# A change to a kernel

A Trainium2 kernel in Tile. Each change is traced through the code before it is run; then its result is given, and at the end why.

## The inputs

From the reference program:

~~~python
D_MODEL = 1024
BATCH = 1
SEQ = 1024
DEPTH = 1
GM_WIDTH = D_MODEL
GM_GROUPS = 8
GM_GROUP_DIM = GM_WIDTH // GM_GROUPS
GM_CHUNK = 128
SSM_D_INNER = 2 * D_MODEL
SSM_HEAD_DIM = 64
SSM_HEADS = SSM_D_INNER // SSM_HEAD_DIM
SSM_GROUPS = 8
SSM_HEADS_PER_GROUP = SSM_HEADS // SSM_GROUPS
SSM_STATE = 128
SSM_CONV = 4
SSM_CHUNK = 128
SSM_CONV_DIM = SSM_D_INNER + 2 * SSM_GROUPS * SSM_STATE
N_BRANCH = 2
SPLITS = (
    GM_WIDTH,
    2 * GM_WIDTH,
    3 * GM_WIDTH,
    3 * GM_WIDTH + SSM_D_INNER,
    3 * GM_WIDTH + SSM_D_INNER + SSM_CONV_DIM,
    3 * GM_WIDTH + SSM_D_INNER + SSM_CONV_DIM + SSM_HEADS,
    3 * GM_WIDTH + SSM_D_INNER + SSM_CONV_DIM + SSM_HEADS + D_MODEL,
)
N_IN = 3 * GM_WIDTH + SSM_D_INNER + SSM_CONV_DIM + SSM_HEADS + N_BRANCH * D_MODEL
EPS = 1e-6
kernel_name = "hybrid_gmlp_ssd_gated_merge"
_drawn_inputs = setup_inputs
def setup_inputs(seed: int = 0) -> dict:
    key = jax.random.key(seed)
    ks = jax.random.split(key, 24)
    nrm = jax.random.normal
    L, D = DEPTH, D_MODEL
    dt0 = jnp.exp(jax.random.uniform(ks[10], (L, SSM_HEADS), minval=np.log(1e-3), maxval=np.log(1e-1)))
    return {
        "x": nrm(ks[0], (BATCH, SEQ, D), jnp.float32),
        "c": nrm(ks[1], (BATCH, D), jnp.float32),
        "ada_w": nrm(ks[2], (L, D, 3 * D), jnp.float32) * D ** -0.5,
        "ada_b": 0.01 * nrm(ks[3], (L, 3 * D), jnp.float32),
        "norm_w": 1.0 + 0.1 * nrm(ks[4], (L, D), jnp.float32),
        "w_in": nrm(ks[5], (L, D, N_IN), jnp.float32) * D ** -0.5,
        "gm_ln_w": 1.0 + 0.1 * nrm(ks[6], (L, GM_WIDTH), jnp.float32),
        "gm_ln_b": 0.01 * nrm(ks[7], (L, GM_WIDTH), jnp.float32),
        "gm_ws": nrm(ks[8], (L, GM_GROUPS, GM_CHUNK, GM_CHUNK), jnp.float32) * GM_CHUNK ** -0.5,
        "gm_bs": 1.0 + 0.1 * nrm(ks[9], (L, GM_GROUPS, GM_CHUNK), jnp.float32),
        "conv_w": nrm(ks[11], (L, SSM_CONV, SSM_CONV_DIM), jnp.float32) * SSM_CONV ** -0.5,
        "conv_b": 0.01 * nrm(ks[12], (L, SSM_CONV_DIM), jnp.float32),
        "dt_bias": dt0 + jnp.log(-jnp.expm1(-dt0)),
        "a_log": jnp.log(jax.random.uniform(ks[13], (L, SSM_HEADS), minval=1.0, maxval=16.0)),
        "d_skip": 1.0 + 0.1 * nrm(ks[14], (L, SSM_HEADS), jnp.float32),
        "ssm_norm_w": 1.0 + 0.1 * nrm(ks[15], (L, SSM_D_INNER), jnp.float32),
        "w_proj_a": nrm(ks[16], (L, GM_WIDTH, D), jnp.float32) * GM_WIDTH ** -0.5,
        "w_proj_b": nrm(ks[17], (L, SSM_D_INNER, D), jnp.float32) * SSM_D_INNER ** -0.5,
        "w_out": nrm(ks[18], (L, D, D), jnp.float32) * D ** -0.5,
        "final_norm_w": 1.0 + 0.1 * nrm(ks[19], (D,), jnp.float32),
    }
def setup_inputs(seed=0):
    import zlib
    import numpy as np
    out = dict(_drawn_inputs(seed))
    spreads = {}
    factors = {'ada_b': 5.493,
     'gm_ln_w': 3.422,
     'gm_ln_b': 39.527,
     'conv_b': 24.003,
     'd_skip': 20.294,
     'gm_bs': 2.72}
    for name, (base, spread) in spreads.items():
        noise = np.random.default_rng([zlib.crc32(name.encode()), seed]).standard_normal(out[name].shape)
        drawn = base * np.exp(spread * noise) if base else spread * noise
        out[name] = __import__('jax').numpy.asarray(drawn.astype(out[name].dtype))
    for name, factor in factors.items():
        out[name] = (out[name] * factor).astype(out[name].dtype)
    return out
~~~

## The kernel

This version passes the check below. Parts that the changes do not touch are left out, as marked.

~~~python
from contextlib import ExitStack, nullcontext
import concourse.bass as bass
import concourse.tile as tile
from concourse import mybir
from concourse._compat import with_exitstack
from concourse.masks import make_identity
F32 = mybir.dt.float32
F32R = mybir.dt.float32r
I32 = mybir.dt.int32
AF = mybir.ActivationFunctionType
ALU = mybir.AluOpType
PSUM = bass.MemoryType.PSUM
DRAM = bass.MemoryType.DRAM
P = 128
D = 1024
S = 1024
KT = D // P
NCH = S // P
NG = 8
HPG = 4
NH = 32
HD = 64
EPS = 1e-6
COL_U, COL_V, COL_ZG = 0, 1024, 2048
COL_Z = 3072
COL_XBC = 5120
COL_DT = 9216
COL_GA, COL_GB = 9248, 10272
@with_exitstack
def hybrid_kernel(
    ctx: ExitStack,
    tc: tile.TileContext,
    x, c, ada_w, ada_b, norm_w, w_in, gm_ln_w, gm_ln_b, gm_ws, gm_bs, conv_w, conv_b,
    dt_bias, a_log, d_skip, ssm_norm_w, w_proj_a, w_proj_b, w_out, final_norm_w,
    out,
):
    nc = tc.nc
    V, A, G, PE = nc.vector, nc.scalar, nc.gpsimd, nc.tensor
    ctx.enter_context(nc.allow_non_contiguous_dma(reason="small parameter vectors"))
    x, out = x[0], out[0]
# ... lines 41 to 47 stand in the diff
    gate_d = dram.tile([1, D], F32, name="gate_d", tag="gate_d")
    th_d = dram.tile([2 * D, S], F32, name="th_d", tag="th_d")
    const = ctx.enter_context(tc.tile_pool(name="const", bufs=1))
    wtp = ctx.enter_context(tc.tile_pool(name="wtp", bufs=2))
    psum = ctx.enter_context(tc.tile_pool(name="psum", bufs=2, space=PSUM))
    def pj_tile(name):
        return psum.tile([P, 1024], F32, name=name, tag="pj", bufs=2)
    def tr_tile(name):
        return psum.tile([P, 512], F32, name=name, tag="tr", bufs=1)
    def cs_tile(name):
        return psum.tile([P, 512], F32, name=name, tag="cs", bufs=1)
    def y_tile(name):
        return psum.tile([P, 512], F32, name=name, tag="y", bufs=2)
    def cst(shape, name, dt=F32):
        return const.tile(shape, dt, name=name, tag=name)
    ident = cst([P, P], "ident")
    make_identity(nc, ident)
    ones = cst([P, P], "ones")
    G.memset(ones, 1.0)
# ... lines 67 to 74 stand in the diff
        for _ in range(3):
            V.tensor_mul(tmp, dst, dst)
            V.scalar_tensor_tensor(tmp, tmp, -0.5, v, op0=ALU.mult, op1=ALU.mult)
            V.scalar_tensor_tensor(dst, tmp, 1.5, dst, op0=ALU.add, op1=ALU.mult)
    def mm3(acc, l, r, first, last):
        (lh, ll), (rh, rl) = l, r
        PE.matmul(acc, lh, rh, start=first, stop=False)
        PE.matmul(acc, lh, rl, start=False, stop=False)
        PE.matmul(acc, ll, rh, start=False, stop=last)
    def f32(t):
        return t.bitcast(F32)
    def load(dst, src, pin=False):
        ins = nc.sync.dma_start(dst, src)
        if pin:
            tc.keep_in_program_order(ins)
    def load_w(src, k0, nk, col, name, pin=False):
        raw = wtp.tile([P, 1024], F32, name=f"r_{name}", tag="wraw", bufs=2)
        hi = wtp.tile([P, 1024], F32R, name=f"h_{name}", tag="whi", bufs=3)
        lo = wtp.tile([P, 1024], F32R, name=f"l_{name}", tag="wlo", bufs=3)
        v = [t[:, : nk * P].rearrange("p (k c) -> p k c", k=nk) for t in (raw, hi, lo)]
        load(v[0], src[k0 * P : (k0 + nk) * P, col : col + P].rearrange("(k p) c -> p k c", p=P), pin)
        A.copy(v[1], v[0])
        G.tensor_sub(v[2], v[0], f32(v[1]))
        return v[1], v[2]
    par = cst([P, P], "par")
    par2 = cst([P, P], "par2")
    cwt = cst([P, P], "cwt")
# ... lines 102 to 108 stand in the diff
    snw = par2[:, 32:48]
    lnw = par2[:, 48:56]
# ... lines 111 to 117 stand in the diff
    for k in range(KT):
        for hs_, nm in ((hhi, "hhi"), (hlo, "hlo")):
            hs_.append([hp.tile([P, 512], F32R, name=f"{nm}{k}_{h}", tag=f"{nm}{k}_{h}") for h in range(2)])
    with tc.tile_pool(name="p0", bufs=1, reuse_waits="tile") as p0:
        xt = [p0.tile([P, D], F32, name=f"x{t}", tag=f"x{t}") for t in range(NCH)]
# ... lines 123 to 125 left out
        for src, n in [(c, 8), (norm_w, 8), (ada_b, 24)]:
            load(pk[0][at : at + n, :], src[0].rearrange("(r q) -> r q", q=P), pin=True)
# ... lines 128 to 132 left out
        for k in range(KT):
# ... lines 134 to 142 left out
            for tag, dt, b in (("wraw", F32, 2), ("whi", F32R, 3), ("wlo", F32R, 3)):
                w = wtp.tile([P, 1024], dt, name=f"{tag}0_{k}", tag=tag, bufs=b)
                v.append(w[:, : NW * P])
            raw, hi, lo = v
            load(raw, w_in[k * P : (k + 1) * P, COL_GA : COL_GA + NW * P], pin=True)
            A.copy(hi, raw)
            G.tensor_sub(lo, raw, f32(hi))
            wk.append((hi, lo))
            if k == 0:
                load_x(range(4, NCH))
        V.memset(pkb[:, 0], 0.0)
        at = 0
        for src, n in [(conv_b, 32), (ssm_norm_w, 16), (gm_ln_w, 8), (gm_ln_b, 8)]:
            load(pkb[at : at + n, 0], src[0].rearrange("(r q) -> r q", q=P), pin=True)
            at += n
# ... lines 158 to 164 stand in the diff
        V.tensor_scalar_add(par[:, 24:32], par[:, 24:32], 1.0)
        A.activation(sc, par[:, 0:8], AF.Tanh, scale=0.5)
        V.scalar_tensor_tensor(sc, sc, 1.0, par[:, 0:8], op0=ALU.add, op1=ALU.mult)
        V.tensor_scalar_mul(sc, sc, 0.5)
        def chain(k):
            acc = p0.tile([P, 2, P], F32, name=f"acc{k}", tag="acc", bufs=3)
            if k:
                t = p0.tile([P, 2, P], F32, name=f"acct{k}", tag="acct", bufs=2)
                for i in range(NP):
                    o = t if i else acc
                    G.tensor_mul(o, aw[k][:, i], sc[:, i : i + 1].unsqueeze(2).to_broadcast([P, 2, P]))
                    if i:
                        G.tensor_add(acc, acc, t)
# ... lines 178 to 184 left out
        ssq = p0.tile([P, NCH], F32, name="ssq", tag="ssq")
# ... lines 186 to 196 left out
        accs = []
        for i in range(2):
            pt = pj_tile(f"p_f{i}")
# ... lines 200 to 212 left out
        def transposes(k):
            for h in range(2):
                px = tr_tile(f"px{k}_{h}")
# ... lines 216 to 223 left out
        def rows_of_h(k):
            md = mds[k]
            for h in range(2):
                xT, hh, hl = xTs[k, h], hhi[k][h], hlo[k][h]
# ... lines 228 to 230 left out
        def first_products(k):
            wh, wl = wk[k]
            for h in range(2):
                hh, hl = hhi[k][h], hlo[k][h]
                for i in range(NW):
                    for lw, r in ((wh, hh), (wl, hh), (wh, hl)):
                        PE.matmul(accs[i][h], lw[:, i * P : (i + 1) * P], r,
                                  start=(k == 0 and lw is wh and r is hh), stop=(k == KT - 1 and r is hl))
# ... lines 239 to 241 left out
        for k in range(KT):
            if k + 1 < KT:
                with tc.high_priority():
                    transposes(k + 1)
                    modulation(k + 1)
# ... lines 247 to 258 stand in the diff
            rh, rl = rows(k)
            for lw, r in ((wh, rh), (wh, rl), (wl, rh)):
                for h in range(2):
# ... lines 262 to 268 stand in the diff
            if k % 2:
                yield
    def tblock(src, col, name, rows, k0=0, nk=KT, pin=False, last=False):
        got = []
        for _ in tblock_units(src, col, name, rows, k0, nk, got.append, pin, last):
            pass
        return got[0]
    def hrows(k):
        return hhi[k], hlo[k]
    with tc.tile_pool(name="p1", bufs=1, reuse_waits="tile") as p1:
        def n4(name, dt=F32):
            return p1.tile([P, 1024], dt, name=name, tag="n4", bufs=10)
        def raw4(name):
            return p1.tile([P, 1024], F32, name=name, tag="nraw", bufs=2)
        def vz(name):
            return p1.tile([P, 1024], F32, name=name, tag="vz", bufs=8)
        def small(name, tag=None):
            return p1.tile([P, NCH * NH], F32, name=name, tag=tag or name)
        def nblock(parts, name, pin=False):
            w = sum(n for _, n in parts)
# ... lines 289 to 295 stand in the diff
                for col, n in parts:
                    load(
# ... lines 298 to 309 stand in the diff
            for k in range(KT):
                for j in range(2):
                    t = 2 * tp + j
                    ts_ = slice(t % 4 * P, (t % 4 + 1) * P)
                    mm3(ps[:, j * 512 : j * 512 + w],
# ... lines 315 to 344 stand in the diff
            V.tensor_copy((par2, cwt)[i], pp[:, i * P : (i + 1) * P])
        V.tensor_scalar_mul(snw, snw, 0.5)
        def dt_factors():
            n = NCH * NH
            e, q, pl = sp_e, sp_q, sp_p
            V.scalar_tensor_tensor(e, dtr, -1.0, dtr, op0=ALU.mult, op1=ALU.max)
            A.activation(e, e, AF.Exp, scale=-1.0)
            V.tensor_scalar_add(q, e, 2.0)
            V.reciprocal(q, q)
            V.tensor_mul(e, e, q)
            V.tensor_mul(q, e, e)
            V.tensor_scalar_mul(pl, q, 1.0 / 19)
            for m in (17, 15, 13, 11, 9, 7, 5, 3):
                V.scalar_tensor_tensor(pl, pl, 1.0 / m, q, op0=ALU.add, op1=ALU.mult)
            V.scalar_tensor_tensor(pl, pl, 1.0, e, op0=ALU.add, op1=ALU.mult)
            V.tensor_scalar(dtr, dtr, 0.0, 0.5, op0=ALU.max, op1=ALU.mult)
            V.tensor_add(dth, dtr, pl)
            A.activation(abc, abc, AF.Exp)
            V.tensor_scalar_mul(abc, abc, -2.0)
            V.tensor_mul(adt.rearrange("p (a b) -> p a b", a=NCH), dth.rearrange("p (a b) -> p a b", a=NCH),
                         abc.unsqueeze(1).to_broadcast([P, NCH, NH]))
# ... lines 366 to 389 stand in the diff
            for q in range(2):
                pw = tr_tile(f"pw{q}")
                for i in range(4):
                    PE.transpose(pw[:, i * P : (i + 1) * P], wsn[:, q * 4 + i, :], ident)
                V.tensor_copy(wst[:, q * 4 : q * 4 + 4, :], pw.rearrange("p (a b) -> p a b", a=4))
            for q in range(2):
                pr = cs_tile(f"prs{q}")
                PE.matmul(pr, ones, wst[:, q * 4 : q * 4 + 4, :].rearrange("p a b -> p (a b)"), start=True, stop=True)
                for i in range(4):
                    g = q * 4 + i
                    gs = slice(g * P, (g + 1) * P)
                    V.scalar_tensor_tensor(bsb[:, gs], pr[:, i * P : (i + 1) * P], lnb[:, g : g + 1], bsb[:, gs],
# ... lines 402 to 415 stand in the diff
                    ns = slice(n * 512, (n + 1) * 512)
                    PE.matmul(pg, ones, gacc[:, ns], start=True, stop=True)
# ... lines 418 to 434 stand in the diff
        for b in range(2):
# ... lines 436 to 441 stand in the diff
                    V.bn_stats(bst[:, t, b, :], vs)
                    if b:
                        V.bn_aggr(mv[:, t, :], bst[:, t])
                if b:
                    vv = p1.tile([P, 3, 2], F32, name=f"vv{tp}", tag="vv", bufs=2)
                    V.tensor_scalar_add(vv[:, 0, :], mv[:, 2 * tp : 2 * tp + 2, 1], EPS)
                    rsqrt(vv[:, 1, :], vv[:, 0, :], vv[:, 2, :])
                    for t in (2 * tp, 2 * tp + 1):
                        V.tensor_scalar(vn[t], vn[t], mv[:, t, 0:1], vv[:, 1, t % 2 : t % 2 + 1],
                                        op0=ALU.subtract, op1=ALU.mult)
        def mix(g, ug):
            ya = n4(f"ya{g}")
            gs = slice(g * P, (g + 1) * P)
# ... lines 455 to 465 left out
        for g in range(NG):
            ps = tblock(w_in, COL_U + g * P, f"u{g}", hrows, pin=True)
            ug = n4(f"ug{g}")
            A.activation(ug, ps, AF.Gelu_apprx_tanh)
            ps = tblock(w_in, COL_ZG + g * P, f"zg{g}", hrows, pin=True)
            tz = n4(f"tz{g}")
            A.activation(tz, ps, AF.Tanh, scale=0.5)
            V.scalar_tensor_tensor(tz, tz, 1.0, ps, op0=ALU.add, op1=ALU.mult)
            V.scalar_tensor_tensor(ug, tz, 0.5, ug, op0=ALU.mult, op1=ALU.mult)
            ugs.append(ug)
            if g:
                mix(g - 1, ugs[g - 1])
        mix(NG - 1, ugs[NG - 1])
    with tc.tile_pool(name="p2y", bufs=2, reuse_waits="tile") as p2y, \
# ... lines 480 to 486 stand in the diff
                                           op0=ALU.mult, op1=ALU.add)
                th = p2y.tile([P, S], F32, name=f"th_{name}", tag="th", bufs=2)
# ... lines 489 to 511 stand in the diff
            def prep(self, s):
                g, t = self.g, self.t
                nm = f"{g}_{s}"
                dcy = p2.tile([P, HPG, 2, P], F32, name=f"dcy{nm}", tag="dcy")
# ... lines 516 to 601 stand in the diff
                    else:
# ... lines 603 to 628 stand in the diff
        def fillers():
            gi = NW
            for g in range(NG):
                if g < NG - 1:
                    for _ in groups[g + 1].blocks():
                        yield g
                for _ in range(gates[g]):
                    for _ in gate_block(gi):
                        yield g
                    gi += 1
        fill = fillers()
        drawn = [0] * NG
        def draw(g, n):
            while drawn[g] < n:
                w = next(fill, None)
                if w is None:
                    return
                drawn[w] += 1
        for _ in groups[0].blocks():
# ... lines 648 to 666 stand in the diff
                with tc.high_priority():
                    groups[g].post(1)
            draw(g, units)
    hpool.__exit__(None, None, None)
    with tc.tile_pool(name="p4", bufs=1, reuse_waits="tile") as p4:
        def mtile(name, dt=F32):
            return p4.tile([P, S], dt, name=name, tag="m", bufs=17)
        def y8(name, odd):
            return p4.tile([P, S], F32R, name=name, tag="y9" if odd else "y8", bufs=8)
        passes = [(ya_d, w_proj_a, 0, q * 4) for q in range(2)]
        passes += [(yb_d, w_proj_b, 8, q * 4) for q in range(4)]
# ... lines 678 to 683 stand in the diff
            return p4.tile([P, S], F32, name=f"tg{pn}_{dd}", tag="tg", bufs=3)
# ... lines 685 to 700 stand in the diff
                wl = y8(f"wol{k}", k >= 4)
                A.copy(wh, wr)
                V.tensor_sub(wl, wr, f32(wh))
                wo.append((wh, wl))
# ... lines 705 to 707 left out
        ths.append(tg_tile(0, 0))
        for pn, (src, wsrc, th0, k0) in enumerate(passes):
            yhl = nxt
            for dd in range(KT):
                th = ths.pop() if ths else tg_tile(pn, dd)
                ps = tblock(wsrc, dd * P, f"m{pn}_{dd}", lambda k: halves(yhl[k]), k0, 4, pin=pn > 0 or dd > 2,
                            last=pn == 0 and 0 < dd < 3)
# ... lines 715 to 746 left out
        def out_product(ps, t, k, cs, ordered=False):
# ... lines 748 to 764 left out
            sq = p4.tile([P, 4], F32, name=f"sq{t}", tag="sq", bufs=2)
# ... lines 766 to 797 left out
def kernel(**inputs):
# ... lines 799 to 805 left out
    for name in _INS:
        a = _np.ascontiguousarray(inputs[name])
        arrays[f"in_{name}_dram"] = a
        args.append(nc.dram_tensor(f"in_{name}_dram", a.shape, _mybir.dt.from_np(a.dtype), kind="ExternalInput").ap())
    for i, (shape, dtype) in enumerate(_OUTS):
        dt = _mybir.dt.from_np(_np.dtype(dtype))
        args.append(nc.dram_tensor(f"out_{i}_dram", shape, dt, kind="ExternalOutput").ap())
# ... lines 813 to 817 left out
~~~

## The check

Each version is built for the chip and then run in the instruction-level simulator with its race detector on. The run must end, and the outputs must be finite and agree with the reference within bounds. A version can fail by a data race, a semaphore race, a deadlock, NaN or inf, wrong values, a read of memory that it has not written, or a refusal by the build. The simulator fills memory that was never written with NaN and refuses most reads of bytes that still belong to an earlier tile. Tile gives a tile its slot at its first write; tiles of one tag take their slots in the order in which the code first writes them, while other ready work may be reordered; a deadlock over slots is found when the kernel is built.

## Change 1, to the kernel above

~~~diff
--- before.py
+++ after.py
@@ -41,7 +41,8 @@
     ada_w, w_in, gm_ws, gm_bs = ada_w[0], w_in[0], gm_ws[0], gm_bs[0]
     w_proj_a, w_proj_b, w_out = w_proj_a[0], w_proj_b[0], w_out[0]
     dram = ctx.enter_context(tc.tile_pool(name="dram", bufs=1, space=DRAM))
-    sz_d = dram.tile([S, 2048], F32, name="sz_d", tag="sz_d")
+    ea_d = dram.tile([NH, S], F32, name="ea_d", tag="ea_d")
+    rs_d = dram.tile([NG, S], F32, name="rs_d", tag="rs_d")
     acs_d = dram.tile([NH, S], F32, name="acs_d", tag="acs_d")
     ya_d = dram.tile([D, S], F32, name="ya_d", tag="ya_d")
     yb_d = dram.tile([2 * D, S], F32, name="yb_d", tag="yb_d")
@@ -67,8 +68,8 @@
     tri = cst([P, P], "tri")
     G.affine_select(out=tri, in_=ones, compare_op=ALU.is_ge, fill=0.0, base=0,
                     pattern=[[1, P]], channel_multiplier=-1)
-    cmask = cst([P, P], "cmask")
-    G.tensor_scalar_mul(cmask, tri, 0.25)
+    nhalf = cst([P, NCH], "nhalf")
+    V.memset(nhalf, -0.5)
     def rsqrt(dst, v, tmp):
         V.tensor_scalar(dst.bitcast(I32), v.bitcast(I32), -0.5, float(0x5F3759DF),
                         op0=ALU.mult, op1=ALU.add)
@@ -102,7 +103,7 @@
     pkb = cst([P, 2, P], "pkb")
     dtb = cst([P, NH], "dtb")
     abc = cst([P, NH], "abc")
-    dsk = cst([P, NH], "dsk")
+    dskt = cst([P, 16], "dskt")
     sc = cst([P, KT], "sc")
     conv_wt = cwt.rearrange("p (k i) -> p k i", k=4)
     conv_bt = par2[:, 0:32]
@@ -111,7 +112,6 @@
     lnb = par2[:, 56:64]
     NW = 3
     NP = 2
-    NB = 1
     hpool = tc.tile_pool(name="hpool", bufs=1)
     hp = hpool.__enter__()
     hhi, hlo = [], []
@@ -158,7 +158,9 @@
         load(pkb[:, 1], conv_w[0].rearrange("k (i q) -> (k i) q", q=P), pin=True)
         load(dtb, dt_bias.to_broadcast([P, NH]), pin=True)
         load(abc, a_log.to_broadcast([P, NH]), pin=True)
-        load(dsk, d_skip.to_broadcast([P, NH]), pin=True)
+        for hh in range(2):
+            load(dskt[hh * HD : (hh + 1) * HD, :],
+                 d_skip.rearrange("o (i h) -> h o i", h=2)[hh].to_broadcast([HD, 16]), pin=True)
         pp = tr_tile("pp")
         PE.transpose(pp[:, 0:P], pk[0], ident)
         V.tensor_copy(par, pp[:, 0:P])
@@ -247,12 +249,13 @@
                     rows_of_h(k + 1)
             first_products(k)
     dth = cst([P, NCH * NH], "dth")
+    dthq = cst([P, NCH * NH], "dthq")
     dde = cst([P, NCH * NH], "dde")
-    ea4 = cst([P, NCH * NH], "ea4")
-    acs = cst([P, NCH * NH], "acs")
+    nacs = cst([P, NCH * NH], "nacs")
     cd = cst([P, NCH * NH], "cd")
-    V.tensor_scalar_mul(dsk, dsk, 0.5)
-    def tblock_units(src, col, name, rows, k0, nk, done, pin=False, last=False):
+    ssq = cst([P, NG * NCH], "ssq")
+    V.tensor_scalar_mul(dskt, dskt, 0.5)
+    def tblock_units(src, col, name, rows, k0, nk, done, pin=False, last=False, order=False):
         wh, wl = load_w(src, k0, nk, col, name, pin)
         ps = pj_tile(f"p_{name}")
         for k in range(nk):
@@ -262,7 +265,7 @@
                     first = k == 0 and lw is wh and r is rh
                     ins = PE.matmul(ps[:, h * 512 : (h + 1) * 512], lw[:, k, :], r[h],
                                     start=first, stop=(k == nk - 1 and lw is wl))
-                    if last and first:
+                    if order or (last and first):
                         tc.keep_in_program_order(ins)
             if k == nk - 1:
                 done(ps)
@@ -289,7 +292,7 @@
             his, los = [], []
             for k in range(0, KT, 2):
                 v = []
-                for t in (n4(f"nh_{name}_{k}", F32R), n4(f"nl_{name}_{k}", F32R), (vz if name == "b0" and k > 2 else raw4)(f"nr_{name}_{k}")):
+                for t in (n4(f"nh_{name}_{k}", F32R), n4(f"nl_{name}_{k}", F32R), raw4(f"nr_{name}_{k}")):
                     v.append(t[:, : 2 * w].rearrange("p (k c) -> p k c", k=2))
                 hi, lo, raw = v
                 at = 0
@@ -298,12 +301,11 @@
                         raw[:, :, at : at + n],
                         w_in[k * P : (k + 2) * P, col : col + n].rearrange("(k p) c -> p k c", p=P), pin)
                     at += n
-                splits.append(A.copy(hi, raw))
+                A.copy(hi, raw)
                 G.tensor_sub(lo, raw, f32(hi))
                 his += [hi[:, 0, :], hi[:, 1, :]]
                 los += [lo[:, 0, :], lo[:, 1, :]]
             return his, los, w
-        splits = []
         def nproducts(blk, tp, name):
             hi, lo, w = blk
             ps = pj_tile(f"n_{name}_{tp}")
@@ -315,30 +317,25 @@
                         (hhi[k][t // 4][:, ts_], hlo[k][t // 4][:, ts_]), (hi[k], lo[k]),
                         k == 0, k == KT - 1)
             return ps.rearrange("p (j w) -> p j w", j=2)
-        def zpart(ps, lo, w, zc, tp, name):
-            th = vz(f"zt_{name}_{tp}").rearrange("p (j w) -> p j w", j=2)[:, :, :w]
-            A.activation(th, ps[:, :, lo : lo + w], AF.Tanh, scale=0.5)
-            V.scalar_tensor_tensor(th, th, 1.0, ps[:, :, lo : lo + w], op0=ALU.add, op1=ALU.mult)
-            nc.scalar.dma_start(
-                sz_d[2 * tp * P : (2 * tp + 2) * P, zc : zc + w].rearrange("(j p) w -> p j w", p=P), th)
         sgs = [vz(f"sg{i}") for i in range(NW)]
         bsb = p1.tile([P, D], F32, name="bsb", tag="bsb")
         wst = p1.tile([P, NG, P], F32, name="wst", tag="wst")
         gacc = p1.tile([P, D], F32, name="gacc", tag="gacc")
         dtr, sp_e, sp_q, sp_p, adt = [small(n) for n in ("dtr", "sp_e", "sp_q", "sp_p", "adt")]
+        dtt = p1.tile([NH, S], F32, name="dtt", tag="vz", bufs=8)
         with tc.high_priority():
-            blk = nblock([(COL_DT, NH), (COL_Z, 256)], "b0", True)
-        with tc.issue_after(splits[NB].ins):
-            for i in range(NW):
-                for h in range(2):
-                    A.activation(sgs[i][:, h * 512 : (h + 1) * 512], accs[i][h], AF.Tanh, scale=0.5)
-                nc.scalar.dma_start(th_d[i * P : (i + 1) * P, :], sgs[i])
-        dtr3 = dtr.rearrange("p (a b) -> p a b", a=NCH)
-        for tp in range(4):
-            ps = nproducts(blk, tp, "b0")
-            V.tensor_tensor(dtr3[:, 2 * tp : 2 * tp + 2, :], ps[:, :, 0:NH],
-                            dtb.unsqueeze(1).to_broadcast([P, 2, NH]), op=ALU.add)
-            zpart(ps, NH, 256, 0, tp, "b0")
+            pdt = tblock(w_in, COL_DT, "dt", hrows, pin=True)
+        for i in range(NW):
+            for h in range(2):
+                A.activation(sgs[i][:, h * 512 : (h + 1) * 512], accs[i][h], AF.Tanh, scale=0.5)
+            nc.scalar.dma_start(th_d[i * P : (i + 1) * P, :], sgs[i])
+        V.tensor_copy(dtt, pdt[0:NH, :])
+        pt = y_tile("pdtt")
+        for ch in range(NCH):
+            PE.transpose(pt[:, ch * NH : (ch + 1) * NH], dtt[:, ch * P : (ch + 1) * P], ident[0:NH, 0:NH])
+        V.tensor_tensor(dtr.rearrange("p (a b) -> p a b", a=NCH),
+                        pt[:, 0 : NCH * NH].rearrange("p (a b) -> p a b", a=NCH),
+                        dtb.unsqueeze(1).to_broadcast([P, NCH, NH]), op=ALU.add)
         pp = tr_tile("pp1")
         for i in range(2):
             PE.transpose(pp[:, i * P : (i + 1) * P], pkb[:, i], ident)
@@ -366,24 +363,27 @@
             pa = y_tile("pacs")
             PE.matmul(pa[:, 0:n], tri, adt, start=True, stop=True)
             PE.matmul(pa[:, n : 2 * n], ones, adt, start=True, stop=True)
-            V.tensor_copy(acs, pa[:, 0:n])
+            V.tensor_scalar_mul(nacs, pa[:, 0:n], -1.0)
             A.activation(cd, pa[:, n : 2 * n], AF.Exp)
-            V.tensor_sub(dde, pa[:, n : 2 * n], acs)
+            V.tensor_add(dde, pa[:, n : 2 * n], nacs)
             A.activation(dde, dde, AF.Exp)
             V.tensor_mul(dde, dde, dth)
-            A.activation(ea4, acs, AF.Exp)
-            V.tensor_scalar_mul(ea4, ea4, 0.25)
-            act = p1.tile([NH, S], F32, name="act", tag="vz", bufs=8)
+            V.tensor_scalar_mul(dthq, dth, 0.25)
+            act = p1.tile([NH, S], F32, name="act", tag="n4", bufs=10)
+            eact = p1.tile([NH, S], F32, name="eact", tag="n4", bufs=10)
             for q in range(2):
                 pt = y_tile(f"pact{q}")
                 for i in range(4):
                     ch = q * 4 + i
-                    PE.transpose(pt[0:NH, i * P : (i + 1) * P], acs[:, ch * NH : (ch + 1) * NH], ident)
-                V.tensor_copy(act[:, q * 512 : (q + 1) * 512], pt[0:NH, :])
+                    PE.transpose(pt[0:NH, i * P : (i + 1) * P], nacs[:, ch * NH : (ch + 1) * NH], ident)
+                V.tensor_scalar_mul(act[:, q * 512 : (q + 1) * 512], pt[0:NH, :], -1.0)
             nc.scalar.dma_start(acs_d, act)
+            A.activation(eact, act, AF.Exp)
+            V.tensor_scalar_mul(eact, eact, 0.25)
+            nc.scalar.dma_start(ea_d, eact)
         def mix_weights():
             load(bsb, gm_bs.rearrange("g t -> (g t)").unsqueeze(0).to_broadcast([P, D]))
-            wsn = vz("wsn").rearrange("p (g s) -> p g s", g=NG)
+            wsn = n4("wsn").rearrange("p (g s) -> p g s", g=NG)
             load(wsn, gm_ws.rearrange("g t s -> t g s"))
             G.affine_select(out=wsn, in_=wsn, compare_op=ALU.is_ge, fill=0.0, base=0,
                             pattern=[[0, NG], [-1, P]], channel_multiplier=1)
@@ -402,14 +402,14 @@
                                            op0=ALU.mult, op1=ALU.add)
         def gate_part(ks):
             for k in ks:
-                w = vz(f"ag{k}")
+                w = n4(f"ag{k}")
                 load(w, ada_w[k * P : (k + 1) * P, 2048:3072])
                 if k == 0:
                     V.tensor_scalar_mul(gacc, w, sc[:, k : k + 1])
                 else:
                     V.scalar_tensor_tensor(gacc, w, sc[:, k : k + 1], gacc, op0=ALU.mult, op1=ALU.add)
             if ks[-1] == KT - 1:
-                gb = p1.tile([P, D], F32, name="gb", tag="vz", bufs=8)
+                gb = n4("gb")
                 load(gb, ada_b[:, 2048:3072].to_broadcast([P, D]))
                 for n in range(2):
                     pg = y_tile(f"pg{n}")
@@ -418,17 +418,6 @@
                     V.tensor_add(gb[:, ns], pg, gb[:, ns])
                 V.tensor_scalar_mul(gb, gb, 0.5)
                 nc.scalar.dma_start(gate_d, gb[0:1, :])
-        for b, (zc, w) in enumerate([(256, 512), (768, 512), (1280, 512), (1792, 256)]):
-            blk = nblock([(COL_Z + zc, w)], f"z{b}")
-            for tp in range(4):
-                ps = nproducts(blk, tp, f"z{b}")
-                zpart(ps, 0, w, zc, tp, f"z{b}")
-                if b == 0 and tp == 0:
-                    dt_factors()
-                if b == 1 and tp == 0:
-                    mix_weights()
-                if b == 2:
-                    gate_part([2 * tp, 2 * tp + 1])
         vn = [vz(f"vn{t}") for t in range(NCH)]
         mv = p1.tile([P, NCH, 2], F32, name="mv", tag="mv")
         bst = p1.tile([P, NCH, 2, 6], F32, name="bst", tag="bst")
@@ -436,6 +425,12 @@
             blk = nblock([(COL_V + b * 512, 512)], f"v{b}")
             for tp in range(4):
                 ps = nproducts(blk, tp, f"v{b}")
+                if b == 0 and tp == 0:
+                    dt_factors()
+                if b == 0 and tp == 2:
+                    mix_weights()
+                if b == 1:
+                    gate_part([2 * tp, 2 * tp + 1])
                 for t in (2 * tp, 2 * tp + 1):
                     vs = vn[t][:, b * 512 : (b + 1) * 512]
                     A.activation(vs, ps[:, t % 2, :], AF.Gelu_apprx_tanh)
@@ -480,7 +475,7 @@
             tc.tile_pool(name="p2", bufs=2, reuse_waits="tile") as p2:
         def conv_silu(i, name, out_, key):
             def done(ps):
-                ac = p2.tile([P, S], F32, name=f"ac_{name}", tag="ac", bufs=9)
+                ac = p2.tile([P, S], F32, name=f"ac_{name}", tag="ac", bufs=8)
                 A.activation(ac, ps, AF.Identity, scale=conv_wt[:, 3, i : i + 1], bias=conv_bt[:, i : i + 1])
                 for s in (1, 2, 3):
                     V.scalar_tensor_tensor(ac[:, s:], ps[:, : S - s], conv_wt[:, 3 - s, i : i + 1], ac[:, s:],
@@ -489,23 +484,38 @@
                 A.activation(th, ac, AF.Tanh, scale=0.5)
                 V.scalar_tensor_tensor(ac, th, 1.0, ac, op0=ALU.add, op1=ALU.mult)
                 out_[key] = ac
-            return tblock_units(w_in, COL_XBC + i * P, name, hrows, 0, KT, done)
+            return tblock_units(w_in, COL_XBC + i * P, name, hrows, 0, KT, done, order=True)
         def gate_block(i):
             def done(ps):
                 th = p2y.tile([P, S], F32, name=f"sg{i}", tag="th", bufs=2)
                 A.activation(th, ps, AF.Tanh, scale=0.5)
                 nc.scalar.dma_start(th_d[i * P : (i + 1) * P, :], th)
-            return tblock_units(w_in, (COL_GA if i < 8 else COL_GB) + (i % 8) * P, f"g{i}", hrows, 0, KT, done)
+            return tblock_units(w_in, (COL_GA if i < 8 else COL_GB) + (i % 8) * P, f"g{i}", hrows, 0, KT, done,
+                                order=True)
+        def z_block(g, j, out_):
+            def done(ps):
+                th = p2y.tile([P, S], F32, name=f"tz{g}_{j}", tag="th", bufs=2)
+                A.activation(th, ps, AF.Tanh, scale=0.5)
+                if j == 0:
+                    out_["z"] = p2.tile([P, 2, S], F32, name=f"sz{g}", tag="sz", bufs=2)
+                V.scalar_tensor_tensor(out_["z"][:, j], th, 1.0, ps, op0=ALU.add, op1=ALU.mult)
+            return tblock_units(w_in, COL_Z + (2 * g + j) * P, f"z{g}_{j}", hrows, 0, KT, done, order=True)
+        def mm(*a):
+            tc.keep_in_program_order(PE.matmul(*a, start=True, stop=True))
+        def tp(*a):
+            tc.keep_in_program_order(PE.transpose(*a))
         class Group:
             def __init__(self, g):
                 self.g, self.t, self.pre = g, {}, {}
-                self.st, self.yz, self.ssq = None, {}, None
+                self.st, self.yz = None, {}
             def blocks(self):
                 g = self.g
                 yield from conv_silu(24 + g, f"c{g}", self.t, "c")
                 yield from conv_silu(16 + g, f"b{g}", self.t, "b")
                 yield from conv_silu(2 * g, f"x0_{g}", self.t, "x0")
                 yield from conv_silu(2 * g + 1, f"x1_{g}", self.t, "x1")
+                yield from z_block(g, 0, self.t)
+                yield from z_block(g, 1, self.t)
             def fac(self, t, s):
                 g = self.g
                 return t.rearrange("p (c h) -> p c h", h=NH)[:, 2 * s : 2 * s + 2, HPG * g : HPG * (g + 1)]
@@ -516,86 +526,63 @@
                 load(
                     dcy.rearrange("p h i l -> p h (i l)"),
                     acs_d[HPG * g : HPG * (g + 1), s * 256 : (s + 1) * 256].unsqueeze(0).to_broadcast([P, HPG, 256]))
-                sub = self.fac(acs, s)
+                ea = p2.tile([P, 2, 256], F32, name=f"ea{nm}", tag="ea")
+                for j in range(2):
+                    for hh in range(2):
+                        h = HPG * g + 2 * j + hh
+                        load(ea[hh * HD : (hh + 1) * HD, j, :],
+                             ea_d[h : h + 1, s * 256 : (s + 1) * 256].to_broadcast([HD, 256]))
+                d8 = dcy.rearrange("p h i l -> p (h i) l")
+                G.affine_select(out=d8, in_=d8, compare_op=ALU.is_ge, fill=-1e30, base=0,
+                                pattern=[[0, 2 * HPG], [1, P]], channel_multiplier=-1)
+                sub = self.fac(nacs, s)
                 for i in range(2):
                     for h in range(HPG):
-                        V.tensor_scalar(dcy[:, h, i, :], dcy[:, h, i, :], sub[:, i, h : h + 1], 0.0,
-                                        op0=ALU.subtract, op1=ALU.min)
-                A.activation(dcy, dcy, AF.Exp)
+                        A.activation(dcy[:, h, i, :], dcy[:, h, i, :], AF.Exp, bias=sub[:, i, h : h + 1])
                 px = tr_tile(f"px{nm}")
                 pc = cs_tile(f"pc{nm}")
                 for i in range(2):
                     tsl = slice((2 * s + i) * P, (2 * s + i + 1) * P)
-                    PE.matmul(pc[:, i * P : (i + 1) * P], t["b"][:, tsl], t["c"][:, tsl], start=True, stop=True)
-                    PE.transpose(pc[:, 256 + i * P : 256 + (i + 1) * P], t["b"][:, tsl], ident)
-                    PE.transpose(px[:, i * 256 : i * 256 + P], t["x0"][:, tsl], ident)
-                    PE.transpose(px[:, i * 256 + P : i * 256 + 256], t["x1"][:, tsl], ident)
-                cbm = p2.tile([P, 2, P], F32, name=f"cbm{nm}", tag="cbm", bufs=1)
-                V.tensor_mul(cbm, pc[:, 0:256].rearrange("p (i l) -> p i l", i=2),
-                             cmask.unsqueeze(1).to_broadcast([P, 2, P]))
-                bn = []
-                for x_ in "hl":
-                    bn.append(p2.tile([P, 256], F32R, name=f"bn{x_}{nm}", tag=f"bn{x_}"))
-                A.copy(bn[0], pc[:, 256:512])
-                V.tensor_sub(bn[1], pc[:, 256:512], f32(bn[0]))
-                cc = None
-                if True:
-                    c2 = t["c"][:, s * 256 : (s + 1) * 256]
-                    cc = [p2.tile([P, 256], F32R, name=f"cc{x_}{nm}", tag=f"cc{x_}") for x_ in "hl"]
-                    A.copy(cc[0], c2)
-                    G.tensor_sub(cc[1], c2, f32(cc[0]))
+                    mm(pc[:, i * P : (i + 1) * P], t["b"][:, tsl], t["c"][:, tsl])
+                    tp(pc[:, 256 + i * P : 256 + (i + 1) * P], t["b"][:, tsl], ident)
+                    tp(px[:, i * 256 : i * 256 + P], t["x0"][:, tsl], ident)
+                    tp(px[:, i * 256 + P : i * 256 + 256], t["x1"][:, tsl], ident)
+                cb = p2.tile([P, 512], F32, name=f"cb{nm}", tag="cb")
+                A.copy(cb, pc)
+                bn = cb[:, 256:512]
                 xn = p2.tile([P, 512], F32, name=f"xn{nm}", tag="xn")
                 A.copy(xn, px)
                 d3 = dcy.rearrange("p h i l -> p h (i l)")
-                cb3 = cbm.rearrange("p i l -> p (i l)").unsqueeze(1).to_broadcast([P, HPG, 256])
-                V.tensor_mul(d3, d3, cb3)
+                V.tensor_mul(d3, d3, cb[:, 0:256].unsqueeze(1).to_broadcast([P, HPG, 256]))
                 x4 = xn.rearrange("p (i h w) -> p i h w", i=2, h=HPG)
-                res = []
-                dskb = dsk[:, HPG * g : HPG * (g + 1)].unsqueeze(1).to_broadcast([P, 2, HPG])
-                for tag, f in (("xd", self.fac(dth, s)), ("xk", dskb)):
-                    o = p2.tile([P, 512], F32, name=f"{tag}{nm}", tag=tag)
-                    G.tensor_mul(o.rearrange("p (i h w) -> p i h w", i=2, h=HPG), x4,
-                                 f.unsqueeze(3).to_broadcast([P, 2, HPG, HD]))
-                    res.append(o)
+                xd = p2.tile([P, 512], F32, name=f"xd{nm}", tag="xd")
+                G.tensor_mul(xd.rearrange("p (i h w) -> p i h w", i=2, h=HPG), x4,
+                             self.fac(dthq, s).unsqueeze(3).to_broadcast([P, 2, HPG, HD]))
                 ne = 1 if s == 3 else 2
-                xe = [p2.tile([P, 512], F32R, name=f"xe{x_}{nm}", tag=f"xe{x_}")[:, : ne * 256] for x_ in "hl"]
                 G.tensor_mul(x4[:, :ne], x4[:, :ne],
                              self.fac(dde, s)[:, :ne].unsqueeze(3).to_broadcast([P, ne, HPG, HD]))
-                A.copy(xe[0], xn[:, : ne * 256])
-                G.tensor_sub(xe[1], xn[:, : ne * 256], f32(xe[0]))
-                res += [xe, cc]
-                szt = p2.tile([P, 2, 256], F32, name=f"sz{nm}", tag="sz")
-                load(
-                    szt, sz_d[s * 256 : (s + 1) * 256, g * 256 : (g + 1) * 256].rearrange("(i p) w -> p i w", p=P))
-                self.pre[s] = (dcy, bn, res, szt)
+                self.pre[s] = (dcy, bn, xd, xn, ea)
             def main(self, ch):
                 g, s, i = self.g, ch // 2, ch % 2
                 nm = f"{g}_{ch}"
-                dcy, bn, (xd, xk, xe, cc), szt = self.pre[s]
+                dcy, bn, xd, xe, ea = self.pre[s]
+                t = self.t
+                tsl = slice(ch * P, (ch + 1) * P)
                 v3 = lambda t: t.rearrange("p (h w) -> p h w", h=HPG)
+                j2 = lambda t: t.rearrange("p (j l) -> p j l", j=2)
                 hb = lambda t: self.fac(t, s)[:, i].unsqueeze(2).to_broadcast([P, HPG, HD])
                 i2 = slice(i * 256, (i + 1) * 256)
                 yp = y_tile(f"yp{nm}")
+                if ch:
+                    for j in range(2):
+                        mm(yp[:, 256 + j * P : 256 + (j + 1) * P], self.st[:, j * P : (j + 1) * P], t["c"][:, tsl])
                 for h in range(HPG):
-                    PE.matmul(yp[:, h * HD : (h + 1) * HD], dcy[:, h, i, :],
-                              xd[:, i * 256 + h * HD : i * 256 + (h + 1) * HD], start=True, stop=True)
-                if i == 0:
-                    self.yz[s] = p2y.tile([P, 512], F32, name=f"yz{nm}", tag="yz", bufs=3)
-                yz = self.yz[s][:, i2]
-                if ch:
-                    mm3(yp[:, 256:512], [c_[:, i * P : (i + 1) * P] for c_ in cc], self.shl, True, True)
-                    V.tensor_tensor(v3(yz), v3(yp[:, 256:512]), hb(ea4), op=ALU.mult)
-                    G.tensor_add(yz, yz, xk[:, i2])
-                    V.tensor_add(yz, yp[:, 0:256], yz)
-                else:
-                    V.tensor_add(yz, yp[:, 0:256], xk[:, i2])
-                G.tensor_mul(yz, yz, szt[:, i, :])
-                if ch % 4 == 0:
-                    self.ssq = p2.tile([P, 4], F32, name=f"ssq{nm}", tag="ssq")
-                A.activation(szt[:, i, :], yz, AF.Square, accum_out=self.ssq[:, ch % 4 : ch % 4 + 1])
+                    j, hh = h // 2, h % 2
+                    mm(yp[hh * HD : (hh + 1) * HD, j * P : (j + 1) * P],
+                       xd[:, i * 256 + h * HD : i * 256 + (h + 1) * HD], dcy[:, h, i, :])
                 if ch < NCH - 1:
                     sp = cs_tile(f"sp{nm}")
-                    mm3(sp[:, 0:256], [b_[:, i * P : (i + 1) * P] for b_ in bn], [x_[:, i2] for x_ in xe], True, True)
+                    mm(sp[:, 0:256], bn[:, i * P : (i + 1) * P], xe[:, i2])
                     s2 = p2.tile([P, 256], F32, name=f"st{nm}", tag="st", bufs=2)
                     if self.st is None:
                         V.tensor_copy(s2, sp[:, 0:256])
@@ -603,26 +590,36 @@
                         G.tensor_mul(v3(s2), v3(self.st), hb(cd))
                         V.tensor_add(s2, s2, sp[:, 0:256])
                     self.st = s2
-                    self.shl = [p2.tile([P, 256], F32R, name=f"st{x_}{nm}", tag=f"st{x_}") for x_ in "hl"]
-                    A.copy(self.shl[0], s2)
-                    (G if ch % 2 else V).tensor_sub(self.shl[1], s2, f32(self.shl[0]))
+                if ch % 4 == 0:
+                    self.yz[ch // 4] = p2y.tile([P, 2, 512], F32, name=f"yz{nm}", tag="yz")
+                yz = self.yz[ch // 4][:, :, (ch % 4) * P : (ch % 4 + 1) * P]
+                y1 = p2.tile([P, 2, P], F32, name=f"y1{nm}", tag="y1")
+                for j in range(2):
+                    V.scalar_tensor_tensor(y1[:, j], t[f"x{j}"][:, tsl], dskt[:, 2 * g + j : 2 * g + j + 1],
+                                           yp[:, j * P : (j + 1) * P], op0=ALU.mult, op1=ALU.add)
+                if ch:
+                    m = p2.tile([P, 2, P], F32, name=f"ym{nm}", tag="ym")
+                    V.tensor_tensor(m, j2(yp[:, 256:512]), ea[:, :, i * P : (i + 1) * P], op=ALU.mult)
+                    G.tensor_add(y1, y1, m)
+                G.tensor_mul(yz, y1, t["z"][:, :, tsl])
             def post(self, q):
                 g = self.g
                 nm = f"{g}_{q}"
-                rr = p2.tile([P, 2, 4], F32, name=f"rr{nm}", tag="rr")
-                V.tensor_scalar(self.ssq, self.ssq, 1.0 / 1024, EPS, op0=ALU.mult, op1=ALU.add)
-                rsqrt(rr[:, 0], self.ssq, rr[:, 1])
-                yzs = [self.yz[2 * q + i // 2][:, (i % 2) * 256 : (i % 2) * 256 + 256] for i in range(4)]
+                for j in range(2):
+                    nc.scalar.dma_start(
+                        yb_d[(2 * g + j) * P : (2 * g + j + 1) * P, q * 512 : (q + 1) * 512], self.yz[q][:, j])
+                sq = p2y.tile([P, 2, 512], F32, name=f"sq{nm}", tag="sq", bufs=1)
+                A.activation(sq, self.yz[q], AF.Square)
+                G.tensor_add(sq[:, 0], sq[:, 0], sq[:, 1])
+                pq = tr_tile(f"pq{nm}")
                 for i in range(4):
-                    V.tensor_scalar_mul(yzs[i], yzs[i], rr[:, 0, i : i + 1])
-                for j in range(2):
-                    py = tr_tile(f"py{nm}_{j}")
-                    for i in range(4):
-                        PE.transpose(py[:, i * P : (i + 1) * P], yzs[i][:, j * P : (j + 1) * P], ident)
-                    yt = p2y.tile([P, 512], F32, name=f"yt{nm}_{j}", tag="yt")
-                    A.mul(yt, py, snw[:, 2 * g + j : 2 * g + j + 1])
-                    nc.scalar.dma_start(
-                        yb_d[(2 * g + j) * P : (2 * g + j + 1) * P, q * 512 : (q + 1) * 512], yt)
+                    mm(pq[:, i : i + 1], sq[:, 0, i * P : (i + 1) * P], ones[:, 0:1])
+                V.tensor_scalar(ssq[:, g * NCH + q * 4 : g * NCH + q * 4 + 4], pq[:, 0:4], 1.0 / 1024, EPS,
+                                op0=ALU.mult, op1=ALU.add)
+                if q == 1:
+                    c8 = slice(g * NCH, (g + 1) * NCH)
+                    G.tensor_tensor(ssq[:, c8], ssq[:, c8], nhalf, op=ALU.pow)
+                    nc.scalar.dma_start(rs_d[g].rearrange("(c p) -> p c", p=P), ssq[:, c8])
         groups = [Group(g) for g in range(NG)]
         gates = [7 if g == NG - 1 else 1 for g in range(NG)]
         gates[-1] = 16 - NW - sum(gates[:-1])
@@ -648,19 +645,20 @@
             pass
         groups[0].prep(0)
         for g in range(NG):
-            units = (16 if g < NG - 1 else 0) + 4 * gates[g]
+            own = 24 if g < NG - 1 else 0
+            units = own + 4 * gates[g]
             steps = []
             for s in range(4):
+                steps.append((groups[g].main, 2 * s, 0))
                 n = 4 * g + s + 1
                 if n < 4 * NG:
-                    steps.append((groups[n // 4].prep, n % 4, 16 if n // 4 > g else 0))
+                    steps.append((groups[n // 4].prep, n % 4, 18 if n // 4 > g else 0))
+                steps.append((groups[g].main, 2 * s + 1, 0))
                 if s % 2 == 0 and 4 * g + s:
                     m = 4 * g + s - 1
                     steps.append((groups[m // 4].post, m % 4 // 2, 0))
-                steps.append((groups[g].main, 2 * s, 0))
-                steps.append((groups[g].main, 2 * s + 1, 0))
             for k, (f, a, need) in enumerate(steps):
-                draw(g, max(need, units * (k + 1) // len(steps)))
+                draw(g, max(need, units * k // len(steps)))
                 with tc.high_priority():
                     f(a)
             if g == NG - 1:
@@ -678,6 +676,7 @@
         mt = [mtile(f"mt{i}") for i in range(KT)]
         mhl = []
         ths = []
+        rb = [None]
         def halves(pair):
             return [[t[:, h * 512 : (h + 1) * 512] for h in range(2)] for t in pair]
         def tg_tile(pn, dd):
@@ -685,16 +684,22 @@
         def operand(pn, i):
             src, _, _, k0 = passes[pn]
             yh, yl = nx1 if (pn, i) == (1, 0) else [y8(f"y{v}{pn}_{i}", pn % 2) for v in "hl"]
-            yr = p4.tile([P, S], F32, name=f"yr{pn}_{i}", tag="yr", bufs=4)
+            yr = p4.tile([P, S], F32, name=f"yr{pn}_{i}", tag="yr", bufs=3)
             load(yr, src[(k0 + i) * P : (k0 + i + 1) * P, :], True)
+            if src is yb_d:
+                n = k0 + i
+                if n % 2 == 0:
+                    rb[0] = p4.tile([P, S], F32, name=f"rb{n}", tag="rb", bufs=1)
+                    load(rb[0], rs_d[n // 2 : n // 2 + 1, :].to_broadcast([P, S]), True)
+                V.scalar_tensor_tensor(yr, yr, snw[:, n : n + 1], rb[0], op0=ALU.mult, op1=ALU.mult)
             (A.copy if pn else V.tensor_copy)(yh, yr)
-            V.tensor_sub(yl, yr, f32(yh))
+            (G if pn else V).tensor_sub(yl, yr, f32(yh))
             return yh, yl
         gate = p4.tile([P, D], F32, name="gate", tag="gate")
         wo = []
         def out_weights(ks):
             for k in ks:
-                wr = p4.tile([P, D], F32, name=f"wor{k}", tag="yr", bufs=4)
+                wr = p4.tile([P, D], F32, name=f"wor{k}", tag="yr", bufs=3)
                 load(wr, w_out[k * P : (k + 1) * P, :], True)
                 G.tensor_mul(wr, wr, gate)
                 wh = y8(f"woh{k}", k >= 4)
~~~

### Trace

1. The diff, in order.
- DRAM: `sz_d` goes; `ea_d` [32,1024] and `rs_d` [8,1024] come.
- Constants: `cmask`, `dsk`, `ea4`, `acs` go; `nhalf`, `dskt` [128,16], `dthq`, `nacs`, `ssq` [128,64] come.
- `dskt` is loaded by two half-partition DMAs.
- `tblock_units` gains `order`, which pins its matmuls.
- p1: dt comes from a `tblock` (tag pj), copied to `dtt` (tag vz) and transposed into a y bank; the z blocks go; `act`, `eact`, `wsn`, `ag`, `gb` move to tag n4 (10 slots).
- p2: ac falls from 9 to 8; z is computed by `z_block` into tag sz; chunk products come out transposed, in fp32; `post` writes unnormalised y and an rstd row.
- The schedule interleaves main, prep, main, post.
- p4: yr falls from 4 to 3, and rb with one slot is added.

2. Does `p_dt` deadlock on pj, whose two slots hold `accs`? Its matmul stands before the `A.activation(sgs[i]..., accs[i][h], AF.Tanh...)` lines that release them. Those activations need only `accs` and vz slots, not `pdt`, and no `order` pins this block's matmuls. They are ready work and may go first. The block's weight load is pinned, but nothing on the tanh path waits for it. No cycle.

3. dt data. Columns 9216..9343 are read; rows 0..31 of `pdt` are dt. `dtt` is [32,1024]; transpose `ch` takes [32,128] with `ident[0:32,0:32]` into 32 columns, 8*32 = 256 of 512. That yields `p (c h)`, which the `dtr` view expects. `dtb` is added after its load.

4. vz slots: sg0..2, `dtt`, vn0..7 make 12 first writes on 8 slots. vn4..7 wait for the sg DMA reads and the transposes, neither of which needs vn. Closed.

5. n4 slots: v0 takes 8, `act` and `eact` make 10, then `wsn` waits for one to be freed. `act` is freed by its DMA and the Exp. v1 takes 8 as v0's products end; ag0 onward use the rest, each freed by its `gacc` update. `gacc` does not wait on v1. `gb` follows. No cycle.

6. Scale factors. conv_silu gives 2*silu for x, b, c. The CB product is therefore 4 times too large; `dthq = 0.25*dth` cancels it, and dth = dt/2 times 2x gives x*dt. The state carries 2B; with 2c that is 4 and `eact*0.25` cancels it. `dskt*0.5` with 2x is right. `yz` holds 2y, so its squares over 1024 are the mean over 256; `snw*0.5` remains. The counts agree.

7. Mask. With `cmask` gone, does the upper part leak? `affine_select` tests l - p >= 0 on `d8` and fills -1e30 elsewhere. Exp of -1e30 plus `nacs` is 0; kept values have acs[l]-acs[p] <= 0, so no inf.

8. Chunk products. For h=3: j=1, hh=1, output partitions 64..127, columns 128..255, lhsT `xd` [128,64], rhs [128,128]: out[w,l] is the sum over s. All four heads share one bank. The Trainium skill on PSUM says `first_mm` clears bits over the written quadrants only and leaves data; every product is single, so nothing accumulates. It also allows different column tiles in one bank together. K is 128 in each, so row tiles do not differ. Off-diagonal columns 256..511 are `st^T c`, rows (hh,w), matching `ea`, whose rows hh*64.. carry head 4g+2j+hh. `dskt[:, 2g+j]` holds heads (2g+j)*2+hh, the same index.

9. In-place `x4 *= dde`: `xd` reads `xn` first in code, a tracked dependency. For s=3 only i=0 is scaled, and chunk 7 makes no state. Operands: each V instruction has at most one PSUM input; GpSimd touches only SBUF (`sq`, `ssq`, `y1`, `ea` paths).

10. p2 slots under pinned PE order. dcy, cb, xn, xd, ea have two slots: prep(s+2) stands after main(2s+2), so main(2s+1), last user of s, is earlier. ac with 8: group g+2's first block is drawn in iteration g+1, after main(7) of g. sz with 2 follows likewise. yz with 2: main(0) of g takes the slot of g-1's first half, posted in iteration g-1; main(4) takes its second half, posted after main(1). cs and tr with one slot are freed by A, V and G work that needs no later PE instruction.

11. Draw counts: a block yields 4 times, six blocks give 24 = `own`. `need` = 18 exceeds the 16 for c, b, x0, x1, so prep(0) finds its tiles. `t["z"]` is set by the end of iteration g, since `draw(g, units)` closes it; group 0 is drawn fully first. Main of the next group therefore finds z written.

12. `post`: pq column i is the sum over partitions for tokens q*512+i*128..; `ssq` column g*8+q*4+i. After q=1, pow -0.5 covers all 8 columns, both written. `rs_d[g]` as `(c p) -> p c` places token c*128+p. Is pow legal on GpSimd `tensor_tensor`? The Trainium skill does not say; no printed line refuses it.

13. Space: removed p2/p2y bytes are cbm 1K, bn 4K, cc 4K, xk 4K, xe 8K, szt 4K, state halves 4K, ac 4K, yt 4K, about 37K. Added: sz 16K, ea 4K, cb 4K, y1 and ym 4K, sq 4K, yz 2K, 34K. It shrinks. p4: yr -4K, rb +4K, equal.

14. p4: rb is loaded for even n and read for n and n+1. Pinned load order is yr(n), rb(n), yr(n+1), yr(n+2), rb(n+2); the last waits for n+1's multiply, whose loads are earlier. `yr` at 3 also serves `out_weights`; its call order is in lines left out, so whether a pinned load could stall behind it is undecided here.

15. Removed waits: `issue_after(splits...)` only ordered ACT work; Tile tracks the data. Shadowed names: `tp` becomes a function after p1's loops end; `ssq` is rebound after p0. Printed uses of removed names are all gone.

16. No fault is established. The riskiest new access is the half-partition fp32 output sharing the `yp` bank, closed by single `start=True` products and column tiles. Residual risk lies in the pow operand and the hidden callers of yr. The forecast is a pass.

Verdict before the run: it passes the check (chance of passing: 80 in 100).

### Result

The version passed the check. It also gave the right result on a Trainium2 chip.

## Why change 1 passed

A near version read memory that it had not written, or went out of bounds:

~~~text
RuntimeError: Attempt to read data for sbuf tensor yz0_4_3295 (id: 348) accessed memory that's potentially conflicting with
  - vn2_837 (line 287, id: 156)
~~~

From that version to this one:

~~~diff
--- before.py
+++ after.py
@@ -508,5 +508,5 @@
             def __init__(self, g):
                 self.g, self.t, self.pre = g, {}, {}
-                self.st, self.yz = None, None
+                self.st, self.yz = None, {}
             def blocks(self):
                 g = self.g
@@ -592,6 +592,6 @@
                     self.st = s2
                 if ch % 4 == 0:
-                    self.yz = p2y.tile([P, 2, 512], F32, name=f"yz{nm}", tag="yz")
-                yz = self.yz[:, :, (ch % 4) * P : (ch % 4 + 1) * P]
+                    self.yz[ch // 4] = p2y.tile([P, 2, 512], F32, name=f"yz{nm}", tag="yz")
+                yz = self.yz[ch // 4][:, :, (ch % 4) * P : (ch % 4 + 1) * P]
                 y1 = p2.tile([P, 2, P], F32, name=f"y1{nm}", tag="y1")
                 for j in range(2):
@@ -608,7 +608,7 @@
                 for j in range(2):
                     nc.scalar.dma_start(
-                        yb_d[(2 * g + j) * P : (2 * g + j + 1) * P, q * 512 : (q + 1) * 512], self.yz[:, j])
+                        yb_d[(2 * g + j) * P : (2 * g + j + 1) * P, q * 512 : (q + 1) * 512], self.yz[q][:, j])
                 sq = p2y.tile([P, 2, 512], F32, name=f"sq{nm}", tag="sq", bufs=1)
-                A.activation(sq, self.yz, AF.Square)
+                A.activation(sq, self.yz[q], AF.Square)
                 G.tensor_add(sq[:, 0], sq[:, 0], sq[:, 1])
                 pq = tr_tile(f"pq{nm}")
~~~

The place that could break is `post(0)`. In the new schedule it is called after `main(5)`: for s=2 the steps are `main(4)`, `prep` of the next section, `main(5)`, then `post` with m = 4g+1, that is group g, q=0. By then `main(4)` has met `if ch % 4 == 0:` again and made a second tile.

This version keeps both halves: `self.yz[ch // 4]` puts chunks 0 to 3 under key 0 and chunks 4 to 7 under key 1, and `post` reads `self.yz[q]`. All four column blocks of key 0 are then written before `post(0)` reads them, and key 1 is read only after the next group's `main(1)`, or for the last group after its own steps end, by `groups[g].post(1)`.

The near version held one attribute. `main(4)` rebound it to `yz0_4`, so `post(0)` read that tile when the code had written only columns 0 to 255 of each 512, by chunks 4 and 5. Columns 256 to 511 still held bytes of an earlier tile, and the message names it: `vn2_837`. Which read tripped is not named; likely the `yb_d` DMA or the `AF.Square` activation.

The deciding rule is the check's, and the message shows it at work: most reads of bytes that still belong to an earlier tile are refused, this one among them.

The trace in hindsight. Step 10 came nearest: its slot account of `yz` (two slots, `main(4)` taking the second half of g-1, posted after `main(1)`) is right. Neither it nor step 12 asked which tile `post(0)` finds after `main(4)`, so the real risk was passed without naming the key that closes it. Step 16 put the riskiest access at `yp` instead.

The pass and the chip result settle the open doubts: `ALU.pow` on GpSimd in step 12, which rested on no stated rule, and the callers of the three `yr` slots in step 14, which rested on left-out lines. The pj release in step 2 also built and ran.

To carry over. When a schedule moves a consumer past the producer of the next tile, check which Python object the consumer's attribute names at that call, and whether all its columns are written by then.
